# A change to a kernel

A Trainium2 kernel in Tile for eight cores. Each change is traced through the code before it is run; then its result is given, and at the end why.

## The inputs

From the reference program:

~~~python
D_MODEL = 1024
BATCH = 1
SEQ = 256
DEPTH = 1
D_RNN = 1024
RNN_BLOCKS = 16
RNN_BW = D_RNN // RNN_BLOCKS
CONV_W = 4
LRU_C = 8.0
N_HEADS = 8
HEAD_DIM = 128
D_ATT = N_HEADS * HEAD_DIM
KV_RANK = 256
IDX_HEADS = 8
IDX_DIM = 64
TOPK_MAX = 256
Q_BLOCK = 128
N_BUCKETS = 32
MAX_DIST = 128
N_EXPERTS = 16
N_GROUPS = 4
EXPERTS_PER_GROUP = N_EXPERTS // N_GROUPS
TOP_K_EXPERTS = 2
D_EXPERT = 512
ALPHA = (2 * DEPTH) ** 0.25
BETA = (8 * DEPTH) ** -0.25
LN_EPS = 1e-5
RMS_EPS = 1e-6
SPLITS = (D_RNN, D_RNN, D_ATT, KV_RANK, IDX_HEADS * IDX_DIM, IDX_DIM, IDX_HEADS, D_MODEL, D_MODEL)
D_IN = sum(SPLITS)
SPLIT_AT = tuple(int(v) for v in np.cumsum(SPLITS)[:-1])
kernel_name = "hybrid_rglru_dsa_groupmoe_deepnorm"
_drawn_inputs = setup_float32
def setup_float32(seed: int = 0) -> dict:
    key = jax.random.key(0)
    ks = jax.random.split(key, 24)
    f32 = jnp.float32
    L = DEPTH
    def nrm(k, shape, scale):
        return jax.random.normal(k, shape, f32) * scale
    u = jax.random.uniform(ks[9], (L, D_RNN), f32, 0.9, 0.999)
    a0 = u ** (1.0 / LRU_C)
    lru_lambda = jnp.log(a0) - jnp.log1p(-a0)
    return {
        "x": nrm(ks[0], (BATCH, SEQ, D_MODEL), 1.0),
        "w_in": nrm(ks[1], (L, D_MODEL, D_IN), D_MODEL ** -0.5),
        "conv_w": nrm(ks[2], (L, CONV_W, D_RNN), CONV_W ** -0.5),
        "conv_b": nrm(ks[3], (L, D_RNN), 0.01),
        "lru_wa": nrm(ks[4], (L, RNN_BLOCKS, RNN_BW, RNN_BW), RNN_BW ** -0.5),
        "lru_ba": nrm(ks[5], (L, D_RNN), 0.01),
        "lru_wx": nrm(ks[6], (L, RNN_BLOCKS, RNN_BW, RNN_BW), RNN_BW ** -0.5),
        "lru_bx": nrm(ks[7], (L, D_RNN), 0.01),
        "lru_lambda": lru_lambda,
        "kv_norm": 1.0 + nrm(ks[8], (L, KV_RANK), 0.02),
        "w_uk": nrm(ks[10], (L, N_HEADS, KV_RANK, HEAD_DIM), KV_RANK ** -0.5),
        "w_uv": nrm(ks[11], (L, N_HEADS, KV_RANK, HEAD_DIM), KV_RANK ** -0.5),
        "proj_rnn": nrm(ks[12], (L, D_RNN, D_MODEL), D_RNN ** -0.5),
        "proj_att": nrm(ks[13], (L, D_ATT, D_MODEL), D_ATT ** -0.5),
        "w_out": nrm(ks[14], (L, D_MODEL, D_MODEL), BETA * D_MODEL ** -0.5),
        "ln1_g": 1.0 + nrm(ks[15], (L, D_MODEL), 0.02),
        "ln1_b": nrm(ks[16], (L, D_MODEL), 0.01),
        "w_router": nrm(ks[17], (D_MODEL, N_EXPERTS), D_MODEL ** -0.5),
        "router_bias": nrm(ks[18], (N_EXPERTS,), 0.01),
        "exp_w_gate": nrm(ks[19], (L, N_EXPERTS, D_MODEL, D_EXPERT), D_MODEL ** -0.5),
        "exp_w_up": nrm(ks[20], (L, N_EXPERTS, D_MODEL, D_EXPERT), D_MODEL ** -0.5),
        "exp_w_down": nrm(ks[21], (L, N_EXPERTS, D_EXPERT, D_MODEL), BETA * D_EXPERT ** -0.5),
        "ln2_g": 1.0 + nrm(ks[22], (L, D_MODEL), 0.02),
        "ln2_b": nrm(ks[23], (L, D_MODEL), 0.01),
        "rel_bias": nrm(jax.random.fold_in(key, 99), (N_BUCKETS, N_HEADS), 0.1),
    }
def setup_float32(seed=0):
    import zlib
    import numpy as np
    out = dict(_drawn_inputs(seed))
    spreads = {}
    factors = {'conv_b': 11.475,
     'lru_ba': 192.604,
     'lru_bx': 64.0,
     'kv_norm': 8.0,
     'ln2_g': 22.71,
     'ln2_b': 46.606,
     'rel_bias': 4.384,
     'ln1_b': 3.211}
    for name, (base, spread) in spreads.items():
        noise = np.random.default_rng([zlib.crc32(name.encode()), seed]).standard_normal(out[name].shape)
        drawn = base * np.exp(spread * noise) if base else spread * noise
        out[name] = __import__('jax').numpy.asarray(drawn.astype(out[name].dtype))
    for name, factor in factors.items():
        out[name] = (out[name] * factor).astype(out[name].dtype)
    return out
def setup_inputs():
    return {k: jnp.asarray(v).astype(jnp.bfloat16) for k, v in setup_float32(0).items()}
~~~

## The kernel

This version passes the check below. Parts that the changes do not touch are left out, as marked.

~~~python
import math
import ml_dtypes
import numpy as np
import concourse.bass as bass
from concourse import mybir
BF = mybir.dt.bfloat16
F16 = mybir.dt.float16
F32 = mybir.dt.float32
A = mybir.ActivationFunctionType
Op = mybir.AluOpType
G8 = [list(range(8))]
ALPHA = 2.0 ** 0.25
NEG = -1.0e30
IMM = -3.0e38
O_XR, O_GR, O_Q, O_CKV, O_QI, O_KI, O_WI, O_GA, O_GB = 0, 1024, 2048, 3072, 3328, 3840, 3904, 3912, 4936
ALLC = ("core_a", "core_b", "hbm")
def input_shard_spec():
    return {
        "conv_w": (None, None, ALLC), "conv_b": (None, ALLC),
        "lru_wa": (None, ALLC, None, None), "lru_wx": (None, ALLC, None, None),
        "lru_ba": (None, ALLC), "lru_bx": (None, ALLC), "lru_lambda": (None, ALLC),
        "w_uk": (None, ALLC, None, None), "w_uv": (None, ALLC, None, None),
        "proj_rnn": (None, None, ALLC), "proj_att": (None, None, ALLC),
        "w_out": (None, ALLC, None), "rel_bias": (None, ALLC),
        "exp_w_gate": (None, ALLC, None, None), "exp_w_up": (None, ALLC, None, None),
        "exp_w_down": (None, ALLC, None, None),
    }
def _buckets():
    d = np.arange(256)
    large = 16 + (np.log(np.maximum(d, 1).astype(np.float32) / np.float32(16))
                  / np.float32(math.log(8.0)) * np.float32(16)).astype(np.int32)
    return np.where(d < 16, d, np.minimum(large, 31))
# ... lines 33 to 67 left out
def kernel(tc, ins, outs):
    nc = tc.nc
    SP = nc.sync
    def after(inst, on):
        tc.add_manual_dep(inst.ins, on.ins.name,
                          mybir.DependencyInfo(mybir.DependencyClass.NoSync, mybir.DependencyReason.DATA))
    class Ordered:
        def __init__(self, eng):
            self.eng, self.last = eng, None
        def __getattr__(self, name):
            fn = getattr(self.eng, name)
            def call(*a, **k):
                r = fn(*a, **k)
                if self.last is not None:
                    after(r, self.last)
                self.last = r
                return r
            return call
    V, S, P, T = Ordered(nc.vector), Ordered(nc.scalar), Ordered(nc.gpsimd), Ordered(nc.tensor)
# ... lines 87 to 93 left out
    d_skew = nc.dram_tensor("d_skew", [128 * 512], BF)
    def gate(inst, on):
        tc.add_manual_dep(inst.ins, on.ins.name,
                          mybir.DependencyInfo(mybir.DependencyClass.Sync, mybir.DependencyReason.DATA))
    with tc.sbuf_pool(name="sb", bufs=1) as sb, tc.psum_pool(name="ps", bufs=7) as psp, \
            tc.psum_pool(name="psw", bufs=1) as psw:
        def bank(shape, dt=F32):
            return psp.tile(shape, dt, name="bank", tag="bank")
        _n = [0]
        def st(shape, dt, name=None):
            _n[0] += 1
            return sb.tile(shape, dt, name=name or f"t{_n[0]}", tag=name or f"t{_n[0]}")
        qx = st([64, 8, 32], F32, "qx")
        mk = st([128, 2, 256], BF, "mk")
        yra = st([128, 8, 256], F16, "yra")
# ... lines 109 to 114 left out
        xs = st([128, 2, 1024], BF, "xs")
        idb = st([128, 128], BF, "idb")
        w_q64 = st([128, 8, 64], BF, "w_q64")
        w_kw = st([128, 8, 72], BF, "w_kw")
        junk = st([128, 4], F32, "junk")
        win = ins["w_in"][0].rearrange("(k p) n -> p k n", p=128)
        SP.dma_start(out=xs[:, 0], in_=ins["x"][0, 0:128, :])
        S.dma_start(out=xs[:, 1], in_=ins["x"][0, 128:256, :])
        P.memset(junk[:], 1.0)
        P.memset(idb[:], 0.0)
        P.affine_select(out=idb[:], in_=idb[:], compare_op=Op.not_equal, fill=1.0, base=0, pattern=[[-1, 128]],
                        channel_multiplier=1)
        pid = SP.partition_id()
        pidv = nc.vector.partition_id()
        c0 = st([128, 416], BF, "c0")
        S.dma_start(out=c0[:], in_=d_c0[:, :])
        oh = st([33, 512], BF, "oh")
        S.dma_start(out=oh[:], in_=d_oh[:, :])
        rel = st([33, 1], BF, "rel")
        P.memset(rel[:], NEG)
        P.dma_start(out=rel[0:32, :], in_=ins["rel_bias"][:, :])
        SP.dma_start(out=w_q64[:], in_=win[:, :, bass.ds(pid * 64 + O_QI, 64)])
        SP.dma_start(out=w_kw[:], in_=win[:, :, O_KI:O_KI + 72])
        prm = st([10, 128], BF, "prm")
        P.dma_start(out=prm[0:4, :], in_=ins["conv_w"][0])
        P.dma_start(out=prm[4:5, :], in_=ins["conv_b"][:, :])
        P.dma_start(out=prm[5:6, :], in_=ins["lru_ba"][:, :])
        P.dma_start(out=prm[6:7, :], in_=ins["lru_bx"][:, :])
        P.dma_start(out=prm[7:8, :], in_=ins["lru_lambda"][:, :])
        P.dma_start(out=prm[8:10, :], in_=ins["kv_norm"][0].rearrange("(a b) -> a b", a=2))
        w_xr = st([128, 8, 128], BF, "w_xr")
        SP.dma_start(out=w_xr[:], in_=win[:, :, bass.ds(pid * 128 + O_XR, 128)])
        cau = st([32, 256], F32, "cau")
        SP.dma_start(out=cau[:], in_=d_cau[bass.ds(pid, 1)].rearrange("o p f -> (o p) f"))
        wab = st([128, 2, 64], BF, "wab")
# ... lines 150 to 155 left out
        hm8, i4, dqs = c0[64:72, 0:256], c0[:, 256:288], c0[0:4, 288:416]
        selt, ltri, ones16, iota = c16[:, 0:64], c16[:, 64:192], c16[:, 192:320], c16[:, 320:576]
        with tc.collective(replica_groups=G8, sems=12, shared_outs=[
                qx[:], mk[:], yra[:], yaa[:], rs1[:], x1a[:], cwa[:], rs2[:], fin[:]]) as cc:
            sems = list(cc.sems)
            def send(k, dst, src, **kw):
                return cc.remote_dma_broadcast_einops(dst, src, remote_sem=sems[k], **kw)
            wz = st([128, 512], BF, "wz")
            V.memset(wz[:], 0.0)
            warm = psw.tile([128, 512], F32, name="warm", tag="warm")
            def keep(n, w=512):
                for _ in range(n):
                    T.matmul(warm[:, 0:w], wz[:, 0:128], wz[:, 0:w], start=True, stop=True)
# ... lines 169 to 173 left out
            P.tensor_copy(idf[:], idb[:])
            xT = st([128, 8, 256], BF, "xT")
            for t in range(2):
                pt = bank([128, 8, 128], BF)
                for k in range(8):
                    T.transpose(pt[:, k], xs[:, t, k * 128:(k + 1) * 128], idb[:])
                V.tensor_copy(xT[:, 0:5, t * 128:(t + 1) * 128], pt[:, 0:5])
                S.copy(xT[:, 5:8, t * 128:(t + 1) * 128], pt[:, 5:8])
            def colmm(w, m=128):
                pb = bank([128, 256])
                for k in range(8):
                    T.matmul(pb[0:m], w[:, k], xT[:, k], start=(k == 0), stop=(k == 7))
                return pb
# ... lines 187 to 189 left out
            i0 = send(0, qx[:], qi[:].rearrange("p s t j -> p s (t j)"), rearrange="R p (S o) n -> S p (R o) n")
            cc.wait_inc(sems[0], i0, acquire=[qx[:]])
            pk = colmm(w_kw, 72)
            ki = st([64, 256], F32, "ki")
# ... lines 194 to 204 left out
            V.tensor_copy(wv[64:72], pk[64:72].rearrange("p (t s j) -> p t s j", t=2, s=8)[:, :, bass.ds(pidv, 1), :])
            pv = st([128, 10], F32, "pv")
            V.tensor_copy(pv[:], pp[:])
            bv = st([128, 512], BF, "bv")
            V.tensor_copy(bv[:], pbv[:])
            S.activation(out=sp4[:, 0:1], in_=pv[:, 7:8], func=A.Softplus, scale=-1.0)
            pw = bank([128, 2, 32])
            for t in range(2):
                T.matmul(pw[:, t], hm32[64:72, t * 128:(t + 1) * 128], wv[64:72].rearrange("p t o j -> p (t o j)"),
                         start=True, stop=True)
            wsel = st([128, 2, 32], F32, "wsel")
            V.scalar_tensor_tensor(out=wsel[:], in0=pw[:], scalar=0.125 * 8.0 ** -0.5,
                                   in1=i4.unsqueeze(1).to_broadcast([128, 2, 32]), op0=Op.mult, op1=Op.mult)
            def wload(name, off, n):
                w = st([128, 8, n], BF, name)
                return w, SP.dma_start(out=w[:], in_=win[:, :, bass.ds(pid * n + off, n)])
            w_ckv = st([128, 8, 256], BF, "w_ckv")
            gate(SP.dma_start(out=w_ckv[:], in_=win[:, :, O_CKV:O_CKV + 256]), g_x0)
            gate(SP.dma_start(out=wuk[:], in_=ins["w_uk"][0, 0].rearrange("(k p) d -> p k d", p=128)), g_x0)
            gate(SP.dma_start(out=wuv[:], in_=ins["w_uv"][0, 0].rearrange("(k p) d -> p k d", p=128)), g_x0)
            w_gr, ld = wload("w_gr", O_GR, 128)
            gate(ld, g_x0)
            ld = SP.dma_start(out=d_skew[:].rearrange("(p f) -> p f", p=128), in_=bv[:])
            gate(ld, g_x0)
            w_q, ld = wload("w_q", O_Q, 128)
            gate(ld, g_x0)
            bs = st([128, 2, 256], BF, "bs")
            sk = d_skew[0:128 * 511].rearrange("(p f) -> p f", p=128)
            for t in range(2):
                SP.dma_start(out=bs[:, t], in_=sk[:, 255 - 128 * t:511 - 128 * t])
            w_ga, ld = wload("w_ga", O_GA, 128)
            gate(ld, g_x0)
            w_gb, ld = wload("w_gb", O_GB, 128)
            gate(ld, g_x0)
            own = st([128, 64], BF, "own")
# ... lines 240 to 250 left out
            for i, k in enumerate(("ln1_g", "ln1_b")):
                gate(SP.dma_start(out=lnp_c[i * 8:(i + 1) * 8, :], in_=ins[k][0].rearrange("(a b) -> a b", a=8)), g_x0)
            gate(SP.dma_start(out=p_r[:], in_=ins["proj_rnn"][0].rearrange("(p k) n -> p k n", p=128)), g_x0)
            rl = st([128, 2, 256], F32, "rl")
            for t in range(2):
                psc = bank([128, 256])
                T.matmul(psc[:], qx[:, 4 * t:4 * t + 4].rearrange("p a b -> p (a b)"), ki[:], start=True, stop=True)
                if t == 0:
                    S.activation(out=rl[:, t], in_=psc[:], func=A.Relu)
                else:
                    V.tensor_scalar(out=rl[:, t], in0=psc[:], scalar1=0.0, scalar2=None, op0=Op.max)
            S.activation(out=sp4[:, 3:4], in_=sp4[:, 0:1], func=A.Tanh)
            P.tensor_scalar(out=sp4[:, 1:2], in0=sp4[:, 0:1], scalar1=4.0, scalar2=None, op0=Op.mult)
            P.tensor_scalar(out=sp4[:, 2:3], in0=sp4[:, 0:1], scalar1=-4.0, scalar2=None, op0=Op.mult)
            pss = bank([32, 256])
            for t in range(2):
                T.matmul(pss[:], wsel[:, t], rl[:, t], start=(t == 0), stop=(t == 1))
            sc = st([32, 256], F32, "sc")
            V.tensor_tensor(out=sc[:], in0=pss[:], in1=cau[:], op=Op.add)
            hb = st([128, 2], F32, "hb")
            dg = st([128, 4, 128], F16, "dg")
            side = [lambda: V.tensor_scalar(out=hb[:], in0=pv[:, 5:7], scalar1=0.5, scalar2=None, op0=Op.mult)]
            side += [lambda k=k: V.tensor_scalar(out=dg[:, k], in0=idh[:], scalar1=pv[:, k:k + 1], scalar2=None, op0=Op.mult)
                     for k in range(4)]
            for r in range(8):
                m8 = st([32, 8], F32, f"m8_{r % 2}")
                V.max(out=m8[:], in_=sc[:])
                if side:
                    side.pop()()
                V.match_replace(out=sc[:], in_to_replace=m8[:], in_values=sc[:], imm_value=IMM)
            msk = st([32, 256], BF, "msk")
            g_mk = V.tensor_scalar(out=msk[:], in0=sc[:], scalar1=IMM, scalar2=NEG, op0=Op.not_equal, op1=Op.mult)
            inc = 0
            for t in range(2):
                inc += send(1, mk[:, t], msk[t * 16:t * 16 + 16, :], repeat="R j f -> S (R j) f")
            cc.wait_inc(sems[1], inc, acquire=[mk[:]])
            gate(SP.dma_start(out=p_a[:], in_=ins["proj_att"][0].rearrange("(p k) n -> p k n", p=128)), g_mk)
            gate(SP.dma_start(out=w_o[:], in_=ins["w_out"][0]), g_mk)
# ... lines 289 to 293 left out
            wd = st([128, 2, 4, 1024], BF, "wd")
            def chunk(which, e, h, on):
                d, nm_, n = {"g": (wg, "exp_w_gate", 8), "u": (wu, "exp_w_up", 8), "d": (wd, "exp_w_down", 4)}[which]
                src = ins[nm_][0, e].rearrange("(k p) n -> p k n", p=128)
                gate(SP.dma_start(out=d[:, e, h * n // 2:(h + 1) * n // 2], in_=src[:, h * n // 2:(h + 1) * n // 2]), on)
            chunk("g", 0, 0, g_mk)
            mh = st([128, 2], F32, "mh")
            P.memset(mh[:], -0.5)
            wkg = st([128, 2, 128], F32, "wkg")
            wvg = st([128, 2, 128], F32, "wvg")
            for w, src in ((wkg, wuk), (wvg, wuv)):
                P.tensor_tensor(out=w[:], in0=src[:], in1=pv[:, 8:10].unsqueeze(2).to_broadcast([128, 2, 128]), op=Op.mult)
            pxr = colmm(w_xr)
            xpd = st([128, 259], F16, "xpd")
            P.memset(xpd[:, 0:3], 0.0)
            S.copy(xpd[:, 3:259], pxr[:])
            csq = st([128, 256], F32, "csq")
            ssq = st([128, 2], F32, "ssq")
            pcs = []
            def ckv_half(t):
                pc = bank([128, 256])
                for k in range(8):
                    T.matmul(pc[:], xT[:, k, t * 128:(t + 1) * 128], w_ckv[:, k], start=(k == 0), stop=(k == 7))
                pcs.append(pc)
            ckv_half(0)
            pcv = bank([128, 256])
            for k in range(4):
                T.matmul(pcv[:], dg[:, k], xpd[:, k:k + 256], start=(k == 0), stop=(k == 3))
            S.activation(out=csq[:], in_=pcs[0][:], func=A.Square, scale=0.0625, accum_out=ssq[:, 0:1])
            xr = st([128, 256], F16, "xr")
            S.activation(out=xr[:], in_=pcv[:], func=A.Identity, bias=pv[:, 4:5])
            ckv_half(1)
            S.activation(out=csq[:], in_=pcs[1][:], func=A.Square, scale=0.0625, accum_out=ssq[:, 1:2])
            rst = st([128, 2], F32, "rst")
            P.tensor_scalar(out=rst[:], in0=ssq[:], scalar1=1e-6, scalar2=None, op0=Op.add)
            P.tensor_tensor(out=rst[:], in0=rst[:], in1=mh[:], op=Op.pow)
            pga = bank([128, 2, 256])
            for i in range(2):
                for b in range(2):
                    T.matmul(pga[b * 64:(b + 1) * 64, i], wab[b * 64:(b + 1) * 64, i], xr[b * 64:(b + 1) * 64, :],
                             start=True, stop=True, tile_position=(b * 64, b * 64))
            tr = st([128, 2, 256], F32, "tr")
            for i in range(2):
                S.activation(out=tr[:, i], in_=pga[:, i], func=A.Tanh, scale=0.5, bias=hb[:, i:i + 1])
            th = st([128, 256], F32, "th")
            S.activation(out=th[:], in_=tr[:, 0], func=A.Tanh, scale=sp4[:, 1:2], bias=sp4[:, 1:2])
            aa = st([128, 256], F32, "aa")
            S.activation(out=aa[:], in_=tr[:, 0], func=A.Exp, scale=sp4[:, 2:3], bias=sp4[:, 2:3])
            vv = st([128, 256], F32, "vv")
            S.activation(out=vv[:], in_=aa[:], func=A.Square)
            pgr = colmm(w_gr)
            P.tensor_scalar(out=vv[:], in0=vv[:], scalar1=1.0, scalar2=None, op0=Op.add)
            P.tensor_tensor(out=vv[:], in0=vv[:], in1=th[:], op=Op.mult)
            ckn = st([128, 2, 256], F32, "ckn")
            pct = bank([128, 2, 256])
            for t in range(2):
# ... lines 350 to 355 left out
            S.activation(out=g2[:], in_=pgr[:], func=A.Square, scale=0.044715 ** 0.5)
            P.tensor_scalar(out=g2[:], in0=g2[:], scalar1=1.0, scalar2=None, op0=Op.add)
            P.tensor_tensor(out=g2[:], in0=g2[:], in1=g1[:], op=Op.mult)
            ckT = st([128, 2, 256], F32, "ckT")
            S.copy(ckT[:], pct[:])
            pkk = bank([128, 256])
            for h in range(2):
                T.matmul(pkk[:], wkg[:, h], ckT[:, h], start=(h == 0), stop=(h == 1))
            pq = colmm(w_q)
            kvk = st([128, 256], F32, "kvk")
            S.copy(kvk[:], pkk[:])
            qT = st([128, 256], F32, "qT")
            S.activation(out=qT[:], in_=pq[:], func=A.Copy, scale=128.0 ** -0.5)
            S.activation(out=g2[:], in_=g2[:], func=A.Tanh, scale=0.7978845608028654)
            S.activation(out=vv[:], in_=vv[:], func=A.Sqrt, scale=0.0625)
            plg = [bank([128, 256]), bank([128, 256])]
            for t in range(2):
                T.matmul(plg[t][:], qT[:, t * 128:(t + 1) * 128], kvk[:], start=True, stop=False)
                T.matmul(plg[t][:], idb[:], bs[:, t], start=False, stop=False)
            kvu = st([128, 2, 128], F16, "kvu")
            pku = bank([128, 2, 128])
            for t in range(2):
                for h in range(2):
                    T.matmul(pku[:, t], ckT[:, h, t * 128:(t + 1) * 128], wvg[:, h], start=(h == 0), stop=(h == 1))
            pga2 = colmm(w_ga)
            pgb2 = colmm(w_gb)
            tga = st([128, 256], F32, "tga")
            tgb = st([128, 256], F32, "tgb")
            S.activation(out=tga[:], in_=pga2[:], func=A.Tanh, scale=0.5)
            S.copy(kvu[:], pku[:])
            uu = st([128, 256], F32, "uu")
            gate(P.tensor_tensor(out=vv[:], in0=vv[:], in1=xr[:], op=Op.mult), g_mk)
            V.scalar_tensor_tensor(out=uu[:], in0=tr[:, 1], scalar=1.0, in1=vv[:], op0=Op.add, op1=Op.mult)
            hh = st([128, 256], F32, "hh")
            V.tensor_tensor_scan(out=hh[:], data0=aa[:], data1=uu[:], initial=0.0, op0=Op.mult, op1=Op.add)
            P.tensor_scalar(out=g2[:], in0=g2[:], scalar1=1.0, scalar2=None, op0=Op.add)
            P.tensor_tensor(out=g2[:], in0=g2[:], in1=g1[:], op=Op.mult)
            yr = st([128, 256], F16, "yr")
            P.tensor_tensor(out=yr[:], in0=hh[:], in1=g2[:], op=Op.mult)
            i2 = send(2, yra[:], yr[:], repeat="R (pp k) f -> S (R pp) k f", sizes={"k": 8})
            cc.wait_inc(sems[2], i2, acquire=[yra[:]])
            gs = st([32, 12], F32, "gs")
            P.memset(gs[:], NEG)
            mgr = st([32, 8], F32, "mgr")
            P.memset(mgr[:], 2.0e37)
            mer = st([32, 8], F32, "mer")
            P.memset(mer[:], 2.0e37)
            epsc = st([128, 2], F32, "epsc")
            P.memset(epsc[:, 0:1], 1e-5)
            P.memset(epsc[:, 1:2], 0.5)
            on32 = st([128, 2, 32], F32, "on32")
            P.memset(on32[:, 0], -1.0)
            P.memset(on32[:, 1], 1.0)
            nm = st([128, 2], F32, "nm")
            pe = st([128, 2, 256], F16, "pe")
            sm = st([128, 2], F32, "sm")
# ... lines 412 to 420 left out
                V.tensor_reduce(out=nm[:, t:t + 1], in_=plg[t][:], op=Op.max, axis=mybir.AxisListType.X, negate=True)
                S.activation(out=pe[:, t], in_=plg[t][:], func=A.Exp, bias=nm[:, t:t + 1],
                             accum_out=sm[:, t:t + 1])
            for t in range(2):
                V.reciprocal(rsm[:, t:t + 1], sm[:, t:t + 1])
                V.tensor_scalar(out=pn[:, t], in0=pe[:, t], scalar1=rsm[:, t:t + 1], scalar2=None, op0=Op.mult)
                for k in range(2):
# ... lines 428 to 432 left out
            i3 = send(3, yaa[:], ya[:], repeat="R (pp k) f -> S (R pp) k f", sizes={"k": 8})
            cc.wait_inc(sems[3], i3, acquire=[yaa[:]])
            chunk("u", 0, 0, g_ya)
            chunk("g", 0, 1, g_ya)
            S.activation(out=tgb[:], in_=pgb2[:], func=A.Tanh, scale=0.5)
            S.activation(out=junk[:, 0:1], in_=pe[:, 1, 0:1], func=A.Sqrt, scale=0.0)
            ppr = bank([128, 256])
            for k in range(8):
                T.matmul(ppr[:], p_r[:, k], yra[:, k], start=(k == 0), stop=(k == 7))
            mr = st([128, 256], F16, "mr")
# ... lines 443 to 446 left out
                for h in range(2):
                    pms[t, h] = bank([128, 512])
                    T.matmul(pms[t, h][:], mr[:, t * 128:(t + 1) * 128], w_o[:, h * 512:(h + 1) * 512], start=True, stop=False)
            wrg = st([128, 8, 16], F32, "wrg")
            wrb = st([128, 8, 16], F32, "wrb")
            ppa = bank([128, 256])
            for k in range(8):
                T.matmul(ppa[:], p_a[:, k], yaa[:, k], start=(k == 0), stop=(k == 7))
# ... lines 455 to 460 left out
            for t in range(2):
# ... lines 462 to 467 left out
                i4_ = send(4 + t, rs1[:, t], mx[:, t], rearrange="R (S j) f -> S (R j) f")
                cc.wait_inc(sems[4 + t], i4_, acquire=[rs1[:, t]])
            chunk("u", 0, 1, g_mx[1])
            chunk("g", 1, 0, g_mx[1])
# ... lines 472 to 476 left out
                             xs[:, t, dq * 256:(dq + 1) * 256], start=(t == 0), stop=(t == 1),
                             tile_position=(0, dq * 32))
            S.activation(out=xo[:], in_=pxo[:], func=A.Copy, scale=ALPHA)
            plc = bank([128, 16], BF)
            T.transpose(plc[:], lnp_c[:], idb[0:16, 0:16])
            gcol = st([128, 16], F32, "gcol")
            S.copy(gcol[:], plc[:])
            P.tensor_tensor(out=wrg[:], in0=w_rt[:], in1=gcol[:, 0:8].unsqueeze(2).to_broadcast([128, 8, 16]), op=Op.mult)
            P.tensor_tensor(out=wrb[:], in0=w_rt[:], in1=gcol[:, 8:16].unsqueeze(2).to_broadcast([128, 8, 16]), op=Op.mult)
            rb2 = st([32, 16], F32, "rb2")
            P.tensor_scalar(out=rb2[:], in0=rb[:], scalar1=2.0, scalar2=None, op0=Op.mult)
            lnB = st([128, 4, 256], F32, "lnB")
            for i in range(2):
                plp = bank([128, 512])
                T.matmul(plp[:], dqs, lnp[:, 2 * i:2 * i + 2].rearrange("p a b -> p (a b)"), start=True, stop=True)
                S.copy(lnB[:, 2 * i:2 * i + 2].rearrange("p a b -> p (a b)"), plp[:])
            pzt = bank([128, 2, 128])
            def rs_sum(rs):
                pz = bank([128, 256])
                for t in range(2):
                    for dq in range(4):
                        T.matmul(pz[dq * 32:(dq + 1) * 32, :], selt[:, t * 32:(t + 1) * 32],
                                 rs[:, t, dq * 256:(dq + 1) * 256], start=(t == 0), stop=(t == 1),
                                 tile_position=(0, dq * 32), skip_group_check=True)
                return pz
            def ln_stats(pz, resid, name):
                z = st([128, 256], F32, name + "z")
                ss = st([128, 2], F32, name + "ss")
# ... lines 505 to 513 left out
                return z, pst, gz
            def ln_finish(z, pst, gi, out_dt, name):
                mv = st([128, 4], F32, name + "mv")
                V.tensor_copy(mv[:, 0:2], pst[:])
                V.scalar_tensor_tensor(out=mv[:, 2:3], in0=mv[:, 0:1], scalar=mv[:, 0:1], in1=mv[:, 1:2],
                                       op0=Op.mult, op1=Op.subtract)
                S.activation(out=mv[:, 3:4], in_=mv[:, 2:3], func=A.Sqrt, scale=-1.0, bias=epsc[:, 0:1])
                zg = st([128, 256], F32, name + "zg")
                V.scalar_tensor_tensor(out=zg[:], in0=z[:], scalar=mv[:, 0:1], in1=lnB[:, gi],
                                       op0=Op.subtract, op1=Op.mult)
                V.reciprocal(mv[:, 3:4], mv[:, 3:4])
                o = st([128, 256], out_dt, name + "o")
                V.scalar_tensor_tensor(out=o[:], in0=zg[:], scalar=mv[:, 3:4], in1=lnB[:, gi + 1],
                                       op0=Op.mult, op1=Op.add)
                return o, mv
# ... lines 529 to 535 left out
                for h in range(2):
                    T.matmul(prt[:], zT[:, h, dq * 32:(dq + 1) * 32], wrg[:, dq * 2 + h],
                             start=(dq == 0 and h == 0), stop=(dq == 3 and h == 1))
            pgw = bank([32, 2, 16])
            for i, w in enumerate((wrg, wrb)):
                for k in range(8):
                    T.matmul(pgw[:, i], on32[:, i], w[:, k], start=(k == 0), stop=(k == 7))
            gwn = st([32, 2, 16], F32, "gwn")
            x1, mv1 = ln_finish(z1, pst1, 0, F16, "l1")
            S.copy(gwn[:], pgw[:])
            S.activation(out=junk[:, 1:2], in_=mv1[:, 3:4], func=A.Silu, scale=0.0)
            keep(8)
            inc = 0
            for dq in range(4):
                for t in range(2):
                    inc += send(6, x1a[:, t, dq * 256:(dq + 1) * 256], x1[dq * 32 + t * 16:dq * 32 + t * 16 + 16, :],
                                repeat="R j f -> S (R j) f")
            cc.wait_inc(sems[6], inc, acquire=[x1a[:]])
            lg = st([32, 16], F32, "lg")
            V.scalar_tensor_tensor(out=lg[:], in0=gwn[:, 0], scalar=mv1[0:32, 0:1], in1=prt[:], op0=Op.mult, op1=Op.add)
# ... lines 556 to 588 left out
            for t in range(2):
                inc += send(7, cwa[:, t].unsqueeze(1),
                            cb[t * 16:t * 16 + 16, :].rearrange("p (s e) -> p s e", s=8),
                            rearrange="R j (S o) e -> S (R j) o e")
            cc.wait_inc(sems[7], inc, acquire=[cwa[:]])
            chunk("u", 1, 1, g_cb)
            for e in range(2):
# ... lines 596 to 609 left out
            ysum = st([128, 2, 1024], F16, "ysum")
            def moe_pass(s0, first):
                pm = st([128, 2, 2, 64], F16, "pm")
                pmw = st([128, 2, 2, 64], F16, "pmw")
# ... lines 614 to 679 left out
        for hf in range(2):
# ... lines 681 to 683 left out
~~~

## The check

Each version is built for the chip and then run in the instruction-level simulator with its race detector on. The run must end, and the outputs must be finite and agree with the reference within bounds. A version can fail by a data race, a semaphore race, a deadlock, NaN or inf, wrong values, a read of memory that it has not written, or a refusal by the build. The simulator fills memory that was never written with NaN and refuses most reads of bytes that still belong to an earlier tile. Tile gives a tile its slot at its first write; tiles of one tag take their slots in the order in which the code first writes them, while other ready work may be reordered; a deadlock over slots is found when the kernel is built.

## Change 1, to the kernel above

~~~diff
--- before.py
+++ after.py
@@ -142,8 +142,8 @@
         P.dma_start(out=prm[6:7, :], in_=ins["lru_bx"][:, :])
         P.dma_start(out=prm[7:8, :], in_=ins["lru_lambda"][:, :])
         P.dma_start(out=prm[8:10, :], in_=ins["kv_norm"][0].rearrange("(a b) -> a b", a=2))
-        w_xr = st([128, 8, 128], BF, "w_xr")
-        SP.dma_start(out=w_xr[:], in_=win[:, :, bass.ds(pid * 128 + O_XR, 128)])
+        w_ckv = st([128, 8, 256], BF, "w_ckv")
+        SP.dma_start(out=w_ckv[:], in_=win[:, :, O_CKV:O_CKV + 256])
         cau = st([32, 256], F32, "cau")
         SP.dma_start(out=cau[:], in_=d_cau[bass.ds(pid, 1)].rearrange("o p f -> (o p) f"))
         wab = st([128, 2, 64], BF, "wab")
@@ -174,11 +174,11 @@
             P.tensor_copy(idf[:], idb[:])
             xT = st([128, 8, 256], BF, "xT")
             for t in range(2):
-                pt = bank([128, 8, 128], BF)
-                for k in range(8):
-                    T.transpose(pt[:, k], xs[:, t, k * 128:(k + 1) * 128], idb[:])
-                V.tensor_copy(xT[:, 0:5, t * 128:(t + 1) * 128], pt[:, 0:5])
-                S.copy(xT[:, 5:8, t * 128:(t + 1) * 128], pt[:, 5:8])
+                for hf in range(2):
+                    pt = bank([128, 4, 128], BF)
+                    for k in range(4):
+                        T.transpose(pt[:, k], xs[:, t, (hf * 4 + k) * 128:(hf * 4 + k + 1) * 128], idb[:])
+                    (V.tensor_copy if hf == 0 else S.copy)(xT[:, hf * 4:hf * 4 + 4, t * 128:(t + 1) * 128], pt[:])
             def colmm(w, m=128):
                 pb = bank([128, 256])
                 for k in range(8):
@@ -205,35 +205,55 @@
             V.tensor_copy(wv[64:72], pk[64:72].rearrange("p (t s j) -> p t s j", t=2, s=8)[:, :, bass.ds(pidv, 1), :])
             pv = st([128, 10], F32, "pv")
             V.tensor_copy(pv[:], pp[:])
+            dg = st([128, 4, 128], F16, "dg")
+            for k in range(4):
+                V.tensor_scalar(out=dg[:, k], in0=idh[:], scalar1=pv[:, k:k + 1], scalar2=None, op0=Op.mult)
+            hb = st([128, 2], F32, "hb")
+            V.tensor_scalar(out=hb[:], in0=pv[:, 5:7], scalar1=0.5, scalar2=None, op0=Op.mult)
+            S.activation(out=sp4[:, 0:1], in_=pv[:, 7:8], func=A.Softplus, scale=-1.0)
             bv = st([128, 512], BF, "bv")
-            V.tensor_copy(bv[:], pbv[:])
-            S.activation(out=sp4[:, 0:1], in_=pv[:, 7:8], func=A.Softplus, scale=-1.0)
+            rl = st([128, 2, 256], F32, "rl")
+            psc = []
+            for t in range(2):
+                psc.append(bank([128, 256]))
+                T.matmul(psc[t][:], qx[:, 4 * t:4 * t + 4].rearrange("p a b -> p (a b)"), ki[:], start=True, stop=True)
             pw = bank([128, 2, 32])
             for t in range(2):
                 T.matmul(pw[:, t], hm32[64:72, t * 128:(t + 1) * 128], wv[64:72].rearrange("p t o j -> p (t o j)"),
                          start=True, stop=True)
+            S.activation(out=rl[:, 0], in_=psc[0][:], func=A.Relu)
             wsel = st([128, 2, 32], F32, "wsel")
             V.scalar_tensor_tensor(out=wsel[:], in0=pw[:], scalar=0.125 * 8.0 ** -0.5,
                                    in1=i4.unsqueeze(1).to_broadcast([128, 2, 32]), op0=Op.mult, op1=Op.mult)
+            V.tensor_scalar(out=rl[:, 1], in0=psc[1][:], scalar1=0.0, scalar2=None, op0=Op.max)
+            V.tensor_copy(bv[:], pbv[:])
+            S.activation(out=sp4[:, 3:4], in_=sp4[:, 0:1], func=A.Tanh)
+            P.tensor_scalar(out=sp4[:, 1:2], in0=sp4[:, 0:1], scalar1=4.0, scalar2=None, op0=Op.mult)
+            P.tensor_scalar(out=sp4[:, 2:3], in0=sp4[:, 0:1], scalar1=-4.0, scalar2=None, op0=Op.mult)
+            pss = bank([32, 256])
+            for t in range(2):
+                T.matmul(pss[:], wsel[:, t], rl[:, t], start=(t == 0), stop=(t == 1))
+            sc = st([32, 256], F32, "sc")
+            V.tensor_tensor(out=sc[:], in0=pss[:], in1=cau[:], op=Op.add)
             def wload(name, off, n):
                 w = st([128, 8, n], BF, name)
                 return w, SP.dma_start(out=w[:], in_=win[:, :, bass.ds(pid * n + off, n)])
-            w_ckv = st([128, 8, 256], BF, "w_ckv")
-            gate(SP.dma_start(out=w_ckv[:], in_=win[:, :, O_CKV:O_CKV + 256]), g_x0)
+            w_xr, ld = wload("w_xr", O_XR, 128)
+            gate(ld, g_x0)
+            w_gr, ld = wload("w_gr", O_GR, 128)
+            gate(ld, g_x0)
             gate(SP.dma_start(out=wuk[:], in_=ins["w_uk"][0, 0].rearrange("(k p) d -> p k d", p=128)), g_x0)
             gate(SP.dma_start(out=wuv[:], in_=ins["w_uv"][0, 0].rearrange("(k p) d -> p k d", p=128)), g_x0)
-            w_gr, ld = wload("w_gr", O_GR, 128)
+            w_q, ld = wload("w_q", O_Q, 128)
             gate(ld, g_x0)
             ld = SP.dma_start(out=d_skew[:].rearrange("(p f) -> p f", p=128), in_=bv[:])
             gate(ld, g_x0)
-            w_q, ld = wload("w_q", O_Q, 128)
+            w_ga, ld = wload("w_ga", O_GA, 128)
             gate(ld, g_x0)
             bs = st([128, 2, 256], BF, "bs")
             sk = d_skew[0:128 * 511].rearrange("(p f) -> p f", p=128)
             for t in range(2):
                 SP.dma_start(out=bs[:, t], in_=sk[:, 255 - 128 * t:511 - 128 * t])
-            w_ga, ld = wload("w_ga", O_GA, 128)
-            gate(ld, g_x0)
             w_gb, ld = wload("w_gb", O_GB, 128)
             gate(ld, g_x0)
             own = st([128, 64], BF, "own")
@@ -251,32 +271,9 @@
             for i, k in enumerate(("ln1_g", "ln1_b")):
                 gate(SP.dma_start(out=lnp_c[i * 8:(i + 1) * 8, :], in_=ins[k][0].rearrange("(a b) -> a b", a=8)), g_x0)
             gate(SP.dma_start(out=p_r[:], in_=ins["proj_rnn"][0].rearrange("(p k) n -> p k n", p=128)), g_x0)
-            rl = st([128, 2, 256], F32, "rl")
-            for t in range(2):
-                psc = bank([128, 256])
-                T.matmul(psc[:], qx[:, 4 * t:4 * t + 4].rearrange("p a b -> p (a b)"), ki[:], start=True, stop=True)
-                if t == 0:
-                    S.activation(out=rl[:, t], in_=psc[:], func=A.Relu)
-                else:
-                    V.tensor_scalar(out=rl[:, t], in0=psc[:], scalar1=0.0, scalar2=None, op0=Op.max)
-            S.activation(out=sp4[:, 3:4], in_=sp4[:, 0:1], func=A.Tanh)
-            P.tensor_scalar(out=sp4[:, 1:2], in0=sp4[:, 0:1], scalar1=4.0, scalar2=None, op0=Op.mult)
-            P.tensor_scalar(out=sp4[:, 2:3], in0=sp4[:, 0:1], scalar1=-4.0, scalar2=None, op0=Op.mult)
-            pss = bank([32, 256])
-            for t in range(2):
-                T.matmul(pss[:], wsel[:, t], rl[:, t], start=(t == 0), stop=(t == 1))
-            sc = st([32, 256], F32, "sc")
-            V.tensor_tensor(out=sc[:], in0=pss[:], in1=cau[:], op=Op.add)
-            hb = st([128, 2], F32, "hb")
-            dg = st([128, 4, 128], F16, "dg")
-            side = [lambda: V.tensor_scalar(out=hb[:], in0=pv[:, 5:7], scalar1=0.5, scalar2=None, op0=Op.mult)]
-            side += [lambda k=k: V.tensor_scalar(out=dg[:, k], in0=idh[:], scalar1=pv[:, k:k + 1], scalar2=None, op0=Op.mult)
-                     for k in range(4)]
             for r in range(8):
                 m8 = st([32, 8], F32, f"m8_{r % 2}")
                 V.max(out=m8[:], in_=sc[:])
-                if side:
-                    side.pop()()
                 V.match_replace(out=sc[:], in_to_replace=m8[:], in_values=sc[:], imm_value=IMM)
             msk = st([32, 256], BF, "msk")
             g_mk = V.tensor_scalar(out=msk[:], in0=sc[:], scalar1=IMM, scalar2=NEG, op0=Op.not_equal, op1=Op.mult)
@@ -299,51 +296,42 @@
             chunk("g", 0, 0, g_mk)
             mh = st([128, 2], F32, "mh")
             P.memset(mh[:], -0.5)
+            xpd = st([128, 259], F16, "xpd")
+            P.memset(xpd[:, 0:3], 0.0)
+            epsc = st([128, 2], F32, "epsc")
+            P.memset(epsc[:, 0:1], 1e-5)
+            P.memset(epsc[:, 1:2], 0.5)
+            gs = st([32, 12], F32, "gs")
+            P.memset(gs[:], NEG)
+            mgr = st([32, 8], F32, "mgr")
+            P.memset(mgr[:], 2.0e37)
+            mer = st([32, 8], F32, "mer")
+            P.memset(mer[:], 2.0e37)
+            on32 = st([128, 2, 32], F32, "on32")
+            P.memset(on32[:, 0], -1.0)
+            P.memset(on32[:, 1], 1.0)
+            csq = st([128, 256], F32, "csq")
+            ssq = st([128, 2], F32, "ssq")
+            pcs = []
+            for t in range(2):
+                pc = bank([128, 256])
+                for k in range(8):
+                    T.matmul(pc[:], xT[:, k, t * 128:(t + 1) * 128], w_ckv[:, k], start=(k == 0), stop=(k == 7))
+                S.activation(out=csq[:], in_=pc[:], func=A.Square, scale=0.0625, accum_out=ssq[:, t:t + 1])
+                pcs.append(pc)
+            rst = st([128, 2], F32, "rst")
+            P.tensor_scalar(out=rst[:], in0=ssq[:], scalar1=1e-6, scalar2=None, op0=Op.add)
+            P.tensor_tensor(out=rst[:], in0=rst[:], in1=mh[:], op=Op.pow)
             wkg = st([128, 2, 128], F32, "wkg")
             wvg = st([128, 2, 128], F32, "wvg")
             for w, src in ((wkg, wuk), (wvg, wuv)):
                 P.tensor_tensor(out=w[:], in0=src[:], in1=pv[:, 8:10].unsqueeze(2).to_broadcast([128, 2, 128]), op=Op.mult)
             pxr = colmm(w_xr)
-            xpd = st([128, 259], F16, "xpd")
-            P.memset(xpd[:, 0:3], 0.0)
             S.copy(xpd[:, 3:259], pxr[:])
-            csq = st([128, 256], F32, "csq")
-            ssq = st([128, 2], F32, "ssq")
-            pcs = []
-            def ckv_half(t):
-                pc = bank([128, 256])
-                for k in range(8):
-                    T.matmul(pc[:], xT[:, k, t * 128:(t + 1) * 128], w_ckv[:, k], start=(k == 0), stop=(k == 7))
-                pcs.append(pc)
-            ckv_half(0)
+            pgr = colmm(w_gr)
             pcv = bank([128, 256])
             for k in range(4):
                 T.matmul(pcv[:], dg[:, k], xpd[:, k:k + 256], start=(k == 0), stop=(k == 3))
-            S.activation(out=csq[:], in_=pcs[0][:], func=A.Square, scale=0.0625, accum_out=ssq[:, 0:1])
-            xr = st([128, 256], F16, "xr")
-            S.activation(out=xr[:], in_=pcv[:], func=A.Identity, bias=pv[:, 4:5])
-            ckv_half(1)
-            S.activation(out=csq[:], in_=pcs[1][:], func=A.Square, scale=0.0625, accum_out=ssq[:, 1:2])
-            rst = st([128, 2], F32, "rst")
-            P.tensor_scalar(out=rst[:], in0=ssq[:], scalar1=1e-6, scalar2=None, op0=Op.add)
-            P.tensor_tensor(out=rst[:], in0=rst[:], in1=mh[:], op=Op.pow)
-            pga = bank([128, 2, 256])
-            for i in range(2):
-                for b in range(2):
-                    T.matmul(pga[b * 64:(b + 1) * 64, i], wab[b * 64:(b + 1) * 64, i], xr[b * 64:(b + 1) * 64, :],
-                             start=True, stop=True, tile_position=(b * 64, b * 64))
-            tr = st([128, 2, 256], F32, "tr")
-            for i in range(2):
-                S.activation(out=tr[:, i], in_=pga[:, i], func=A.Tanh, scale=0.5, bias=hb[:, i:i + 1])
-            th = st([128, 256], F32, "th")
-            S.activation(out=th[:], in_=tr[:, 0], func=A.Tanh, scale=sp4[:, 1:2], bias=sp4[:, 1:2])
-            aa = st([128, 256], F32, "aa")
-            S.activation(out=aa[:], in_=tr[:, 0], func=A.Exp, scale=sp4[:, 2:3], bias=sp4[:, 2:3])
-            vv = st([128, 256], F32, "vv")
-            S.activation(out=vv[:], in_=aa[:], func=A.Square)
-            pgr = colmm(w_gr)
-            P.tensor_scalar(out=vv[:], in0=vv[:], scalar1=1.0, scalar2=None, op0=Op.add)
-            P.tensor_tensor(out=vv[:], in0=vv[:], in1=th[:], op=Op.mult)
             ckn = st([128, 2, 256], F32, "ckn")
             pct = bank([128, 2, 256])
             for t in range(2):
@@ -356,56 +344,59 @@
             S.activation(out=g2[:], in_=pgr[:], func=A.Square, scale=0.044715 ** 0.5)
             P.tensor_scalar(out=g2[:], in0=g2[:], scalar1=1.0, scalar2=None, op0=Op.add)
             P.tensor_tensor(out=g2[:], in0=g2[:], in1=g1[:], op=Op.mult)
+            xr = st([128, 256], F16, "xr")
+            S.activation(out=xr[:], in_=pcv[:], func=A.Identity, bias=pv[:, 4:5])
             ckT = st([128, 2, 256], F32, "ckT")
             S.copy(ckT[:], pct[:])
+            pq = colmm(w_q)
+            pga = bank([128, 2, 256])
+            for i in range(2):
+                for b in range(2):
+                    T.matmul(pga[b * 64:(b + 1) * 64, i], wab[b * 64:(b + 1) * 64, i], xr[b * 64:(b + 1) * 64, :],
+                             start=True, stop=True, tile_position=(b * 64, b * 64))
+            tr = st([128, 2, 256], F32, "tr")
+            for i in range(2):
+                S.activation(out=tr[:, i], in_=pga[:, i], func=A.Tanh, scale=0.5, bias=hb[:, i:i + 1])
             pkk = bank([128, 256])
             for h in range(2):
                 T.matmul(pkk[:], wkg[:, h], ckT[:, h], start=(h == 0), stop=(h == 1))
-            pq = colmm(w_q)
-            kvk = st([128, 256], F32, "kvk")
-            S.copy(kvk[:], pkk[:])
             qT = st([128, 256], F32, "qT")
             S.activation(out=qT[:], in_=pq[:], func=A.Copy, scale=128.0 ** -0.5)
             S.activation(out=g2[:], in_=g2[:], func=A.Tanh, scale=0.7978845608028654)
-            S.activation(out=vv[:], in_=vv[:], func=A.Sqrt, scale=0.0625)
+            P.tensor_scalar(out=g2[:], in0=g2[:], scalar1=1.0, scalar2=None, op0=Op.add)
+            P.tensor_tensor(out=g2[:], in0=g2[:], in1=g1[:], op=Op.mult)
+            kvk = st([128, 256], F32, "kvk")
+            S.copy(kvk[:], pkk[:])
+            th = st([128, 256], F32, "th")
+            S.activation(out=th[:], in_=tr[:, 0], func=A.Tanh, scale=sp4[:, 1:2], bias=sp4[:, 1:2])
+            aa = st([128, 256], F32, "aa")
+            S.activation(out=aa[:], in_=tr[:, 0], func=A.Exp, scale=sp4[:, 2:3], bias=sp4[:, 2:3])
+            vv = st([128, 256], F32, "vv")
+            S.activation(out=vv[:], in_=aa[:], func=A.Square)
+            S.activation(out=junk[:, 2:3], in_=vv[:, 0:1], func=A.Sqrt, scale=0.0)
             plg = [bank([128, 256]), bank([128, 256])]
             for t in range(2):
                 T.matmul(plg[t][:], qT[:, t * 128:(t + 1) * 128], kvk[:], start=True, stop=False)
                 T.matmul(plg[t][:], idb[:], bs[:, t], start=False, stop=False)
+            V.scalar_tensor_tensor(out=vv[:], in0=vv[:], scalar=1.0, in1=th[:], op0=Op.add, op1=Op.mult)
+            uu = st([128, 256], F32, "uu")
+            V.scalar_tensor_tensor(out=uu[:], in0=tr[:, 1], scalar=1.0, in1=xr[:], op0=Op.add, op1=Op.mult)
+            S.activation(out=vv[:], in_=vv[:], func=A.Sqrt, scale=0.0625)
+            S.activation(out=junk[:, 3:4], in_=vv[:, 0:1], func=A.Exp, scale=0.0)
+            V.tensor_tensor(out=uu[:], in0=uu[:], in1=vv[:], op=Op.mult)
+            hh = st([128, 256], F32, "hh")
+            V.tensor_tensor_scan(out=hh[:], data0=aa[:], data1=uu[:], initial=0.0, op0=Op.mult, op1=Op.add)
             kvu = st([128, 2, 128], F16, "kvu")
             pku = bank([128, 2, 128])
             for t in range(2):
                 for h in range(2):
                     T.matmul(pku[:, t], ckT[:, h, t * 128:(t + 1) * 128], wvg[:, h], start=(h == 0), stop=(h == 1))
+            S.copy(kvu[:], pku[:])
             pga2 = colmm(w_ga)
             pgb2 = colmm(w_gb)
             tga = st([128, 256], F32, "tga")
             tgb = st([128, 256], F32, "tgb")
-            S.activation(out=tga[:], in_=pga2[:], func=A.Tanh, scale=0.5)
-            S.copy(kvu[:], pku[:])
-            uu = st([128, 256], F32, "uu")
-            gate(P.tensor_tensor(out=vv[:], in0=vv[:], in1=xr[:], op=Op.mult), g_mk)
-            V.scalar_tensor_tensor(out=uu[:], in0=tr[:, 1], scalar=1.0, in1=vv[:], op0=Op.add, op1=Op.mult)
-            hh = st([128, 256], F32, "hh")
-            V.tensor_tensor_scan(out=hh[:], data0=aa[:], data1=uu[:], initial=0.0, op0=Op.mult, op1=Op.add)
-            P.tensor_scalar(out=g2[:], in0=g2[:], scalar1=1.0, scalar2=None, op0=Op.add)
-            P.tensor_tensor(out=g2[:], in0=g2[:], in1=g1[:], op=Op.mult)
             yr = st([128, 256], F16, "yr")
-            P.tensor_tensor(out=yr[:], in0=hh[:], in1=g2[:], op=Op.mult)
-            i2 = send(2, yra[:], yr[:], repeat="R (pp k) f -> S (R pp) k f", sizes={"k": 8})
-            cc.wait_inc(sems[2], i2, acquire=[yra[:]])
-            gs = st([32, 12], F32, "gs")
-            P.memset(gs[:], NEG)
-            mgr = st([32, 8], F32, "mgr")
-            P.memset(mgr[:], 2.0e37)
-            mer = st([32, 8], F32, "mer")
-            P.memset(mer[:], 2.0e37)
-            epsc = st([128, 2], F32, "epsc")
-            P.memset(epsc[:, 0:1], 1e-5)
-            P.memset(epsc[:, 1:2], 0.5)
-            on32 = st([128, 2, 32], F32, "on32")
-            P.memset(on32[:, 0], -1.0)
-            P.memset(on32[:, 1], 1.0)
             nm = st([128, 2], F32, "nm")
             pe = st([128, 2, 256], F16, "pe")
             sm = st([128, 2], F32, "sm")
@@ -421,6 +412,9 @@
                 V.tensor_reduce(out=nm[:, t:t + 1], in_=plg[t][:], op=Op.max, axis=mybir.AxisListType.X, negate=True)
                 S.activation(out=pe[:, t], in_=plg[t][:], func=A.Exp, bias=nm[:, t:t + 1],
                              accum_out=sm[:, t:t + 1])
+            V.tensor_tensor(out=yr[:], in0=hh[:], in1=g2[:], op=Op.mult)
+            i2 = send(2, yra[:], yr[:], repeat="R (pp k) f -> S (R pp) k f", sizes={"k": 8})
+            cc.wait_inc(sems[2], i2, acquire=[yra[:]])
             for t in range(2):
                 V.reciprocal(rsm[:, t:t + 1], sm[:, t:t + 1])
                 V.tensor_scalar(out=pn[:, t], in0=pe[:, t], scalar1=rsm[:, t:t + 1], scalar2=None, op0=Op.mult)
@@ -434,8 +428,19 @@
             cc.wait_inc(sems[3], i3, acquire=[yaa[:]])
             chunk("u", 0, 0, g_ya)
             chunk("g", 0, 1, g_ya)
+            S.activation(out=tga[:], in_=pga2[:], func=A.Tanh, scale=0.5)
             S.activation(out=tgb[:], in_=pgb2[:], func=A.Tanh, scale=0.5)
             S.activation(out=junk[:, 0:1], in_=pe[:, 1, 0:1], func=A.Sqrt, scale=0.0)
+            wrg = st([128, 8, 16], F32, "wrg")
+            wrb = st([128, 8, 16], F32, "wrb")
+            plc = bank([128, 16], BF)
+            T.transpose(plc[:], lnp_c[:], idb[0:16, 0:16])
+            gcol = st([128, 16], F32, "gcol")
+            S.copy(gcol[:], plc[:])
+            P.tensor_tensor(out=wrg[:], in0=w_rt[:], in1=gcol[:, 0:8].unsqueeze(2).to_broadcast([128, 8, 16]), op=Op.mult)
+            P.tensor_tensor(out=wrb[:], in0=w_rt[:], in1=gcol[:, 8:16].unsqueeze(2).to_broadcast([128, 8, 16]), op=Op.mult)
+            rb2 = st([32, 16], F32, "rb2")
+            P.tensor_scalar(out=rb2[:], in0=rb[:], scalar1=2.0, scalar2=None, op0=Op.mult)
             ppr = bank([128, 256])
             for k in range(8):
                 T.matmul(ppr[:], p_r[:, k], yra[:, k], start=(k == 0), stop=(k == 7))
@@ -447,8 +452,6 @@
                 for h in range(2):
                     pms[t, h] = bank([128, 512])
                     T.matmul(pms[t, h][:], mr[:, t * 128:(t + 1) * 128], w_o[:, h * 512:(h + 1) * 512], start=True, stop=False)
-            wrg = st([128, 8, 16], F32, "wrg")
-            wrb = st([128, 8, 16], F32, "wrb")
             ppa = bank([128, 256])
             for k in range(8):
                 T.matmul(ppa[:], p_a[:, k], yaa[:, k], start=(k == 0), stop=(k == 7))
@@ -477,14 +480,12 @@
                              xs[:, t, dq * 256:(dq + 1) * 256], start=(t == 0), stop=(t == 1),
                              tile_position=(0, dq * 32))
             S.activation(out=xo[:], in_=pxo[:], func=A.Copy, scale=ALPHA)
-            plc = bank([128, 16], BF)
-            T.transpose(plc[:], lnp_c[:], idb[0:16, 0:16])
-            gcol = st([128, 16], F32, "gcol")
-            S.copy(gcol[:], plc[:])
-            P.tensor_tensor(out=wrg[:], in0=w_rt[:], in1=gcol[:, 0:8].unsqueeze(2).to_broadcast([128, 8, 16]), op=Op.mult)
-            P.tensor_tensor(out=wrb[:], in0=w_rt[:], in1=gcol[:, 8:16].unsqueeze(2).to_broadcast([128, 8, 16]), op=Op.mult)
-            rb2 = st([32, 16], F32, "rb2")
-            P.tensor_scalar(out=rb2[:], in0=rb[:], scalar1=2.0, scalar2=None, op0=Op.mult)
+            pgw = bank([32, 2, 16])
+            for i, w in enumerate((wrg, wrb)):
+                for k in range(8):
+                    T.matmul(pgw[:, i], on32[:, i], w[:, k], start=(k == 0), stop=(k == 7))
+            gwn = st([32, 2, 16], F32, "gwn")
+            S.copy(gwn[:], pgw[:])
             lnB = st([128, 4, 256], F32, "lnB")
             for i in range(2):
                 plp = bank([128, 512])
@@ -536,15 +537,9 @@
                 for h in range(2):
                     T.matmul(prt[:], zT[:, h, dq * 32:(dq + 1) * 32], wrg[:, dq * 2 + h],
                              start=(dq == 0 and h == 0), stop=(dq == 3 and h == 1))
-            pgw = bank([32, 2, 16])
-            for i, w in enumerate((wrg, wrb)):
-                for k in range(8):
-                    T.matmul(pgw[:, i], on32[:, i], w[:, k], start=(k == 0), stop=(k == 7))
-            gwn = st([32, 2, 16], F32, "gwn")
             x1, mv1 = ln_finish(z1, pst1, 0, F16, "l1")
-            S.copy(gwn[:], pgw[:])
             S.activation(out=junk[:, 1:2], in_=mv1[:, 3:4], func=A.Silu, scale=0.0)
-            keep(8)
+            keep(14)
             inc = 0
             for dq in range(4):
                 for t in range(2):
~~~

### Trace

1. The hunks, in order.
 - Hunk 1: `w_xr` and its SP load leave the early block; `w_ckv` `[128,8,256]` takes the place, loaded ungated.
 - Hunk 2: each `pt` of eight transposes becomes two tiles `[128,4,128]` BF of tag `bank`; V copies `xT[:, 0:4]`, S copies `xT[:, 4:8]`.
 - Hunk 3: `dg`, `hb`, `rl`, `psc` (now two tiles in a list), `pss`, `sc` and the `sp4` operations move up; `bv` moves down; SP weight loads are reordered.
 - Hunk 4: the old copies of those blocks and the `side` list go.
 - Hunk 5: P memsets (`xpd`, `epsc`, `gs`, `mgr`, `mer`, `on32`) move up; the ckv matmuls come before `wkg`/`wvg` and `pxr`; `pgr` comes before `pcv`; the gate chain leaves.
 - Hunk 6: `xr`, `pq`, `pga`, `tr`, `th`, `aa`, `vv`, `uu`, `hh` are reordered; some P work becomes V work; `junk[:, 2:4]` is used; `tga` and send 2 leave.
 - Hunk 7: `yr` moves to V, and send 2 and its wait follow the `pe` loop.
 - Hunk 8: `tga` now follows wait 3; `wrg`, `wrb`, `plc`, `gcol`, `rb2` move up.
 - Hunks 9 to 11: their old sites go; `pgw`/`gwn` precede `lnB`; `keep(8)` becomes `keep(14)`.

2. `w_xr` and `w_ckv`. The first reader of `w_ckv` is the `pc` loop, after its early load. `wload("w_xr", O_XR, 128)` builds `bass.ds(pid * 128 + O_XR, 128)`, the same columns as before, and `pxr = colmm(w_xr)` comes later in the text. Both names are written whole before their reads.

3. Transposes. Are all eight blocks of x covered? At t=0, hf=0, k=0 the column is 0; at hf=0, k=3 it is 384:512; at hf=1, k=0 it is 512:640; at hf=1, k=3 it is 896:1024. Destinations are `xT[:, 0:4]` and `xT[:, 4:8]`, with t choosing columns 0:128 or 128:256. A tile holds 4·128·2 = 1024 bytes per partition, inside a 2 KiB bank. V and S read different tiles, hence different banks. Every slice of `xT` is written.

4. Early scoring. Does T wait for something behind itself, now that `psc` precedes `pw`? `psc` reads `qx`, acquired by `cc.wait_inc(sems[0], i0, ...)`, whose send stands earlier on every core, and `ki`, made from `pk`. `pw` reads `wv`, copied by V before `pv`. V then runs `dg`, `hb`, `wsel`, `rl[:, 1]`, `bv`, `sc`; `wsel` needs only `pw`, and `rl[:, 1]` only `psc[1]`. Neither chain returns to a later T instruction.
 `dg` needs `pv`, copied on the line above, and `idh`, whose definition is in left-out lines; `idf` is made at the xT block, but `idh` itself is unseen and is not guessed at.

5. Banks in that stretch, seven slots. By names the tiles are the qi product, `pk`, `pp`, `pbv`, `psc[0]`, `psc[1]`, `pw`, then `pss`. `pss` is the eighth only if all are still held; `pk` and `pp` are freed by V's `wv` and `pv` copies, which precede everything that waits on `pw`. `pbv` is held longer, but its reader `bv` needs nothing from `pss`. There is space for `pss`.

6. `bv` and `d_skew`. `bv` now waits for `rl[:, 1]`, hence for `qx` of all cores. SP may stand at the `d_skew` store until then, but the qx send precedes it and does not use a later load. The store reads `bv`, and the two `bs` loads read `d_skew` after it. The Trainium skill says that one queue does not order a DMA that reads what an earlier one wrote; completion must be waited for. Tile generates that wait from the recorded write and read of `d_skew`, whichever load stands between, and `w_ga` in place of `w_q` touches other bytes.

7. Top-k loop. The `side` operations go; all five are now issued earlier (`dg` for k=0..3 and `hb`). Round r=0 still runs `max` then `match_replace` on `sc`, r=3 uses `m8_1`, and r=7 ends with 64 values replaced. `sc` is complete from `pss` plus `cau`. The arithmetic is unchanged.

8. Moved memsets. `xpd[:, 0:3]` is still zeroed and 3:259 still copied by S before `pcv` reads `k:k+256`, with last index 258. `epsc`, `gs`, `mgr`, `mer` and `on32` are written earlier than before, ahead of their uses.

9. Banks in the middle. First writes on T run `pc0`, `pc1`, `pxr`, `pgr`, `pcv`, `pct`, `pq`, `pga`, `pkk`, `plg0`, `plg1`, `pku`, `pga2`, `pgb2`. Does `pga`, eighth, find a slot? `pxr` ends at `S.copy(xpd[:, 3:259], pxr[:])`, which `pcv` has already needed. `pkk`, ninth: `pc0`/`pc1` end at `ckn`, which `pct` needed. `plg0` and `plg1` find slots among those of `pc0`/`pc1`, `pgr` (ended by the g1/g2 reads on S, before `xr`) and `pcv` (ended by `xr`). The S order is csq, xpd, g2, xr, ckT, tr, qT, tanh, kvk; each waits on T work of an earlier rank: `xr` on `pcv`, `ckT` on `pct`, `tr` on `pga`, `qT` on `pq`, `kvk` on `pkk`. No S instruction waits for a T instruction that waits for that S instruction or a later one.

10. `tga` is late, so `pga2` and `pgb2` both stay held through attention with `plg0` and `plg1`: four of seven. Three remain until the two `Exp` reads free the `plg` pair, then five. The transposes of `pn` for one t cannot start before that t's `Exp` read, since `pn` needs its column of `sm`. Their allocation is partly in left-out lines, but at least three slots are open at the first of them. S reaches `tga` after the attention copies, and needs no later T work. Then `plc`, `ppr`, four `pms` and `ppa` make seven; `plc` ends at `S.copy(gcol...)`, `ppr` at `mr`. The `pga2`/`pgb2` slots are returned by then.

11. Gate values. Old: vv=(a²+1)·th, sqrt(vv/16), times `xr`, times (tr1+1). New: `V.scalar_tensor_tensor(out=vv, in0=vv, scalar=1.0, in1=th, add, mult)` gives the same product; `uu`=(tr1+1)·`xr`, then times `vv`. The product is equal to rounding. Is the square root safe? `th` = tanh(4s·(tr+1)) with s a softplus and tr ≥ -1, so its argument is not negative. The dropped `gate(..., g_mk)` ordered P after V; the work now follows `g_mk` on V itself.
 `junk[:, 2:3]` and `junk[:, 3:4]` take scale 0.0 of a finite `vv`, giving 0 and 1; width 4 contains both. The first reads `vv` before V rewrites it, and the second reads the root; both accesses are tracked.

12. `g2`: P adds 1 and multiplies by `g1` after S's tanh, then V forms `yr` from `hh` and `g2`, F16 out, all SBUF. Send 2 follows `yr`, and `wait_inc(sems[2])` moves with it. Could attention's mask wait hold it in a circle between cores? That wait is on send 1, which needs only `msk`; send 3 still follows send 2. Increments are unchanged, one semaphore each.

13. Router weights. `plc` reads `lnp_c`, loaded in hunk 3's block; `w_rt` and `rb` have left-out definitions. `pgw` needs `wrg`, `wrb`, `on32`, all written earlier, and closes group i=0 (k=0..7) before group i=1 starts in the same bank, so a cleared accumulate bit harms nothing. `gwn` is copied before its first reader `lg`. `keep(14)` adds matmuls in the private `warm` bank. `tga` is written before `mr`; a hidden earlier reader of it is not visible.

14. Weighing. No printed line yields a cycle, an unwritten read or an illegal operand; P receives no PSUM operand. Riskiest is the longer life of `pga2`, closed by `S.activation(out=tga[:], in_=pga2[:], ...)` standing before `plc`, `ppr` and `pms`. What is left is the unseen `idh`, `w_rt`, `rb` definitions and slot use in attention. The forecast is that the version passes; a slot deadlock is the second choice.

Verdict before the run: it passes the check (chance of passing: 81 in 100).

### Result

The version passed the check.

## Why change 1 passed

A near version read memory that it had not written, or went out of bounds:

~~~text
concourse.bass_interp.WorkerFailure: Worker process crashed during simulation: 1 (exit code 1), 2 (exit code 1), 3 (exit code 1), 4 (exit code 1), 5 (exit code 1), 6 (exit code 1), 7 (exit code 1), 8 (exit code 1)
Worker 1 raised RuntimeError: Attempt to read data for sbuf tensor bv_241 (id: 44) accessed memory that's uninitialized
(The other workers' errors are in this exception's `raised`, and on stderr.)
~~~

From that version to this one:

~~~diff
--- before.py
+++ after.py
@@ -213,4 +213,27 @@
             S.activation(out=sp4[:, 0:1], in_=pv[:, 7:8], func=A.Softplus, scale=-1.0)
             bv = st([128, 512], BF, "bv")
+            rl = st([128, 2, 256], F32, "rl")
+            psc = []
+            for t in range(2):
+                psc.append(bank([128, 256]))
+                T.matmul(psc[t][:], qx[:, 4 * t:4 * t + 4].rearrange("p a b -> p (a b)"), ki[:], start=True, stop=True)
+            pw = bank([128, 2, 32])
+            for t in range(2):
+                T.matmul(pw[:, t], hm32[64:72, t * 128:(t + 1) * 128], wv[64:72].rearrange("p t o j -> p (t o j)"),
+                         start=True, stop=True)
+            S.activation(out=rl[:, 0], in_=psc[0][:], func=A.Relu)
+            wsel = st([128, 2, 32], F32, "wsel")
+            V.scalar_tensor_tensor(out=wsel[:], in0=pw[:], scalar=0.125 * 8.0 ** -0.5,
+                                   in1=i4.unsqueeze(1).to_broadcast([128, 2, 32]), op0=Op.mult, op1=Op.mult)
+            V.tensor_scalar(out=rl[:, 1], in0=psc[1][:], scalar1=0.0, scalar2=None, op0=Op.max)
+            V.tensor_copy(bv[:], pbv[:])
+            S.activation(out=sp4[:, 3:4], in_=sp4[:, 0:1], func=A.Tanh)
+            P.tensor_scalar(out=sp4[:, 1:2], in0=sp4[:, 0:1], scalar1=4.0, scalar2=None, op0=Op.mult)
+            P.tensor_scalar(out=sp4[:, 2:3], in0=sp4[:, 0:1], scalar1=-4.0, scalar2=None, op0=Op.mult)
+            pss = bank([32, 256])
+            for t in range(2):
+                T.matmul(pss[:], wsel[:, t], rl[:, t], start=(t == 0), stop=(t == 1))
+            sc = st([32, 256], F32, "sc")
+            V.tensor_tensor(out=sc[:], in0=pss[:], in1=cau[:], op=Op.add)
             def wload(name, off, n):
                 w = st([128, 8, n], BF, name)
@@ -249,27 +272,4 @@
                 gate(SP.dma_start(out=lnp_c[i * 8:(i + 1) * 8, :], in_=ins[k][0].rearrange("(a b) -> a b", a=8)), g_x0)
             gate(SP.dma_start(out=p_r[:], in_=ins["proj_rnn"][0].rearrange("(p k) n -> p k n", p=128)), g_x0)
-            rl = st([128, 2, 256], F32, "rl")
-            psc = []
-            for t in range(2):
-                psc.append(bank([128, 256]))
-                T.matmul(psc[t][:], qx[:, 4 * t:4 * t + 4].rearrange("p a b -> p (a b)"), ki[:], start=True, stop=True)
-            pw = bank([128, 2, 32])
-            for t in range(2):
-                T.matmul(pw[:, t], hm32[64:72, t * 128:(t + 1) * 128], wv[64:72].rearrange("p t o j -> p (t o j)"),
-                         start=True, stop=True)
-            S.activation(out=rl[:, 0], in_=psc[0][:], func=A.Relu)
-            wsel = st([128, 2, 32], F32, "wsel")
-            V.scalar_tensor_tensor(out=wsel[:], in0=pw[:], scalar=0.125 * 8.0 ** -0.5,
-                                   in1=i4.unsqueeze(1).to_broadcast([128, 2, 32]), op0=Op.mult, op1=Op.mult)
-            V.tensor_scalar(out=rl[:, 1], in0=psc[1][:], scalar1=0.0, scalar2=None, op0=Op.max)
-            V.tensor_copy(bv[:], pbv[:])
-            S.activation(out=sp4[:, 3:4], in_=sp4[:, 0:1], func=A.Tanh)
-            P.tensor_scalar(out=sp4[:, 1:2], in0=sp4[:, 0:1], scalar1=4.0, scalar2=None, op0=Op.mult)
-            P.tensor_scalar(out=sp4[:, 2:3], in0=sp4[:, 0:1], scalar1=-4.0, scalar2=None, op0=Op.mult)
-            pss = bank([32, 256])
-            for t in range(2):
-                T.matmul(pss[:], wsel[:, t], rl[:, t], start=(t == 0), stop=(t == 1))
-            sc = st([32, 256], F32, "sc")
-            V.tensor_tensor(out=sc[:], in0=pss[:], in1=cau[:], op=Op.add)
             for r in range(8):
                 m8 = st([32, 8], F32, f"m8_{r % 2}")
~~~

The place that could most easily have broken is `bv`. Change 1 moves `V.tensor_copy(bv[:], pbv[:])` behind `rl[:, 1]`, while `ld = SP.dma_start(out=d_skew[:].rearrange("(p f) -> p f", p=128), in_=bv[:])` still reads it. Tile builds its dependencies from accesses in the order the code traces them, so the copy must be written above the store. Here it stands before `def wload`, and the store follows, so the store waits for V's write.

In the near version the whole scoring block, that copy with it, stood after the `proj_rnn` load, below the store. The store's read then had no earlier write to depend on, and the simulator stopped with `bv_241 ... accessed memory that's uninitialized`. The two hunks between the versions only move this block, so they carry that fault.

The scoring itself stays sound: `psc` reads `qx` behind the declared count on `sems[0]`, and `pss` reads `wsel` and both halves of `rl` after their writes. The gate product is regrouped, (a²+1)·th under the root, then times (tr1+1)·`xr`, equal to rounding.

On a chip. No chip run of this version is shown, and a pass in the simulator leaves that open.

The trace in hindsight. The forecast was right. Step 6 decided it: `bv` is written above the store that reads it, though the last step ranked `pga2` as riskiest instead. Step 9 is false in "S order is csq, xpd, g2, xr, ckT, tr, qT, tanh, kvk; each waits on T work of an earlier rank" as regards the tanh: it waits directly on P's two `g2` operations, not on T; no circle follows. Step 12 holds if its mask wait is read as the later accesses of `mk`: they wait for send 1's count, and `cc.wait_inc` itself executes nothing. Step 13 is false in "loaded in hunk 3's block": the load of `lnp_c` stands in hunk 4's context lines, unmoved, and still ahead of `plc`. The pass settles the doubts on `idh`, `w_rt`, `rb` and attention's slots, which rested on left-out lines.

To carry over. When a block that writes a tile is moved past DMA issues, check that each write still stands in the code above every DMA that is to read what it writes, since Tile's waits come from accesses in traced order.
